# A change to a kernel

A Trainium2 kernel in raw Bass for eight cores. Each change is traced through the code before it is run; then its result is given, and at the end why.

## The inputs

From the reference program:

~~~python
D_MODEL = 1024
BATCH = 8
SEQ = 4096
DEPTH = 1
MLSTM_HEADS = 4
MLSTM_DIM = D_MODEL
MLSTM_HEAD_DIM = MLSTM_DIM // MLSTM_HEADS
MLSTM_CHUNK = 64
CONV_WIDTH = 3
SGU_DIM = D_MODEL
SGU_GROUPS = 8
SGU_GROUP_DIM = SGU_DIM // SGU_GROUPS
SGU_CHUNK = 128
FF_DIM = 4 * D_MODEL
N_BRANCH = 2
N_GATE_ROWS = 4
F_BIAS_LO = 3.0
F_BIAS_HI = 6.0
EPS = 1e-6
IN_SIZES = (2 * MLSTM_DIM, MLSTM_DIM, MLSTM_DIM, SGU_DIM, SGU_DIM, N_BRANCH * D_MODEL, N_GATE_ROWS * MLSTM_HEADS)
D_IN = 2 * MLSTM_DIM + MLSTM_DIM + MLSTM_DIM + SGU_DIM + SGU_DIM + N_BRANCH * D_MODEL + N_GATE_ROWS * MLSTM_HEADS
kernel_name = 'hybrid_mlstm_sgu_block'
def setup_inputs(seed: int = 0) -> dict:
    key = jax.random.key(seed)
    ks = jax.random.split(key, 20)
    D = D_MODEL
    H = MLSTM_HEADS
    nrm = jax.random.normal
    f32 = jnp.float32
    x = nrm(ks[0], (BATCH, SEQ, D), f32)
    c = nrm(ks[1], (BATCH, D), f32)
    w_ada = nrm(ks[2], (DEPTH, D, 6 * D), f32) * (0.5 * D ** -0.5)
    b_ada = 0.01 * nrm(ks[3], (DEPTH, 6 * D), f32)
    norm1_g = 1.0 + 0.01 * nrm(ks[4], (DEPTH, D), f32)
    norm2_g = 1.0 + 0.01 * nrm(ks[5], (DEPTH, D), f32)
    w_in = nrm(ks[6], (DEPTH, D, D_IN), f32) * D ** -0.5
    f_lin = jnp.linspace(F_BIAS_LO, F_BIAS_HI, H, dtype=f32)
    zeros_h = jnp.zeros((H,), f32)
    b_if = jnp.stack([zeros_h, f_lin, zeros_h, f_lin])[None] + 0.1 * nrm(ks[7], (DEPTH, N_GATE_ROWS, H), f32)
    conv_w = nrm(ks[8], (DEPTH, CONV_WIDTH, 2 * MLSTM_DIM), f32) * CONV_WIDTH ** -0.5
    conv_b = 0.01 * nrm(ks[9], (DEPTH, 2 * MLSTM_DIM), f32)
    mh_g = 1.0 + 0.01 * nrm(ks[10], (DEPTH, MLSTM_DIM), f32)
    ln_v_g = 1.0 + 0.01 * nrm(ks[11], (DEPTH, SGU_DIM), f32)
    ln_v_b = 0.01 * nrm(ks[12], (DEPTH, SGU_DIM), f32)
    w_s = nrm(ks[13], (DEPTH, SGU_GROUPS, SGU_CHUNK, SGU_CHUNK), f32) * SGU_CHUNK ** -0.5
    b_s = 1.0 + 0.1 * nrm(ks[14], (DEPTH, SGU_GROUPS, SGU_CHUNK), f32)
    w_out = nrm(ks[15], (DEPTH, D, D), f32) * D ** -0.5
    w1 = nrm(ks[16], (DEPTH, D, FF_DIM), f32) * D ** -0.5
    w2 = nrm(ks[17], (DEPTH, FF_DIM, D), f32) * FF_DIM ** -0.5
    normf_g = 1.0 + 0.01 * nrm(ks[18], (D,), f32)
    return {'x': x, 'c': c, 'w_ada': w_ada, 'b_ada': b_ada, 'norm1_g': norm1_g, 'norm2_g': norm2_g,
            'w_in': w_in, 'b_if': b_if, 'conv_w': conv_w, 'conv_b': conv_b, 'mh_g': mh_g,
            'ln_v_g': ln_v_g, 'ln_v_b': ln_v_b, 'w_s': w_s, 'b_s': b_s, 'w_out': w_out,
            'w1': w1, 'w2': w2, 'normf_g': normf_g}
~~~

## The kernel

This version passes the check below. Parts that the changes do not touch are left out, as marked.

~~~python
import numpy as np
import ml_dtypes
from contextlib import ExitStack
import concourse.bass as bass
import concourse.mybir as mybir
from concourse.bass_utils import run_bass_kernel_spmd
F32 = mybir.dt.float32
BF16 = mybir.dt.bfloat16
ALU = mybir.AluOpType
AF = mybir.ActivationFunctionType
D = 1024
S = 4096
NT = 32
DIN = 8208
EPS = 1e-6
ARENA_WORDS = 52992
ENGS = ["pe", "act", "dve", "pool", "sp"]
class Res:
    __slots__ = ("name", "lw", "rd")
    def __init__(self, name):
        self.name = name
        self.lw = None
        self.rd = []
class DSem:
    __slots__ = ("handle", "n", "last")
    def __init__(self, handle):
        self.handle = handle
        self.n = 0
        self.last = None
# ... lines 30 to 32 left out
SYNC_LAT = 0.35
class Sched:
    def __init__(self):
        self.all = []
        self.res = {}
        self.seg = 0
        self.by_rank = {0}
        self.lead = 0
        self.consts = []
    def R(self, *key):
        r = self.res.get(key)
        if r is None:
            r = Res(key)
            self.res[key] = r
        return r
# ... lines 48 to 69 left out
        def add(d, is_soft=False):
            if d is not None and d.seg == o.seg:
                deps[d.gid] = d
                (soft if is_soft else hard).add(d.gid)
# ... lines 74 to 110 left out
    def alias(self, old, new):
        prev = []
        for key in old:
            r = self.R(*key)
            prev += ([r.lw] if r.lw is not None else []) + r.rd
        prev = list({o.gid: o for o in prev}.values())
        for key in new:
            r = self.R(*key)
            assert r.lw is None, key
            r.rd = list({o.gid: o for o in r.rd + prev}.values())
    def barrier(self):
        self.seg += 1
# ... lines 123 to 228 left out
def build_program(debug=False):
    nc = bass.Bass("TRN2", target_bir_lowering=False)
    SCH = Sched()
    R = SCH.R
    def din(name, shape, dt=F32):
        return nc.dram_tensor(name, list(shape), dt, kind="ExternalInput").ap()
# ... lines 235 to 254 left out
    identb = din("identb", [128, 128], BF16)
    out = nc.dram_tensor("out", [S, D], F32, kind="ExternalOutput").ap()
    sk = "ExternalOutput" if debug else "Internal"
    mod_d = nc.dram_tensor("mod_d", [6 * D], F32, kind=sk).ap()
    mix_d = nc.dram_tensor("mix_d", [S, D], BF16, kind=sk).ap()
    hf_d = [nc.dram_tensor(f"hf{j}_d", [S, 256], F32, kind=sk).ap() for j in range(2)]
    wq_d = [nc.dram_tensor(f"wq{j}_d", [128, 8, 768], BF16, kind=sk).ap() for j in range(4)]
    wg_d = [nc.dram_tensor(f"wg{j}_d", [128, 8, 512], BF16, kind=sk).ap() for j in range(4)]
    mixa_d = nc.dram_tensor("mixa_d", [S, D], BF16, kind=sk).ap()
    w1_d = nc.dram_tensor("w1_d", [8, 128, 8, 512], BF16, kind=sk).ap()
    w2_d = nc.dram_tensor("w2_d", [8, 128, 4, 1024], BF16, kind=sk).ap()
    wo_d = nc.dram_tensor("wo_d", [2, 128, 8, 512], BF16, kind=sk).ap()
    es = ExitStack()
    with es:
        arena = es.enter_context(nc.sbuf_tensor("arena", [128, ARENA_WORDS], F32))
        ps_all = es.enter_context(nc.psum_tensor("ps", [128, 4096], F32))[:, :]
        banks = [ps_all[:, i * 512:(i + 1) * 512] for i in range(8)]
        esem = {e: es.enter_context(nc.semaphore(f"sem_{e}")) for e in ENGS}
        nsem = [0]
        def new_dsem():
            nsem[0] += 1
            return DSem(es.enter_context(nc.semaphore(f"dsem{nsem[0]}")))
        ptr = [0]
        regions = []
        def alloc(shape, dt=F32, res=(), at=None):
            n = 1
            for s_ in shape[1:]:
                n *= s_
            nb = (n * (4 if dt == F32 else 2) + 31) // 32 * 32
            if at is None:
                off = ptr[0]
                ptr[0] += nb
            else:
                off = at
            assert off + nb <= ARENA_WORDS * 4, ("arena overflow", off + nb)
            keys = [k if isinstance(k, tuple) else (k,) for k in res]
            old = []
            for r in regions:
                if r[0] < off + nb and off < r[1]:
                    assert r[2] and keys, ("no owner", shape, r)
                    old += r[2]
            regions.append((off, off + nb, keys))
            if old:
                SCH.alias(old, keys)
            ap = arena[:, off // 4:(off + nb) // 4]
            if dt != F32:
                ap = ap.bitcast(dt)
            ap = ap[:, 0:n]
            if len(shape) == 3:
                ap = ap.rearrange("p (a b) -> p a b", a=shape[1], b=shape[2])
            return ap
        def bank_bf(i):
            return banks[i][:, :].bitcast(BF16)
        def PB(i):
            return R("bank", i)
        def nfree(ap):
            n = 1
            for s_ in ap.shape[1:]:
                n *= s_
            return n
        def E(eng, fn, reads=(), writes=(), occ=0.3):
            return SCH.op(eng, fn, reads, writes, occ=occ)
        def DMA(q, o_ap, i_ap, reads, writes, sem, pace=(), **kw):
            if q == "pool" and sem is None:
                sem = new_dsem()
            nbytes = nfree(o_ap) * o_ap.shape[0] * (4 if o_ap.dtype == F32 else 2)
            return SCH.op(q, lambda e, o_ap=o_ap, i_ap=i_ap, kw=kw: e.dma_start(out=o_ap, in_=i_ap, **kw),
                          reads, writes, dsem=sem, pace=pace, occ=0.4 if q == "sp" else 0.9, lat=3.0 + nbytes / (280e3 if q == 'sp' else 100e3))
        def MMG(items, reads, writes, share=1):
            def fn(e, items=items):
                ins = None
                for (o_, l_, r_, st, sp) in items:
                    ins = e.matmul(o_, l_, r_, start=st, stop=sp)
                return ins
            t = 0.0
            for (o_, l_, r_, st, sp) in items:
                t += max(64, nfree(r_)) * 0.000417 * (4 if l_.dtype == F32 else 1) + 0.0025
            t /= share
            return SCH.op("pe", fn, reads, writes, occ=t, lat=t + 0.15)
        def TRG(items, reads, writes):
            def fn(e, items=items):
                ins = None
                for (o_, i_) in items:
                    ins = e.transpose(o_, i_, ident)
                return ins
            t = 0.065 * len(items)
            return SCH.op("pe", fn, reads, writes, occ=t, lat=t + 0.15)
        def ACTF(o_, i_, func, reads, writes, eng="act", **kw):
            t = 0.17 + nfree(o_) * 0.000833 + (0.19 if "accum_out" in kw else 0.0)
            t += 0.093 * sum(not isinstance(kw.get(n_, 1.0), float) for n_ in ("scale", "bias"))
            return SCH.op("act", lambda e, o_=o_, i_=i_, func=func, kw=kw: e.activation(o_, i_, func, **kw),
                          reads, writes, occ=t)
        def vcost(eng, o_):
            if eng == "dve":
                return 0.16 if nfree(o_) < 16 else 0.18 + nfree(o_) * 0.00104
            return 0.15 + nfree(o_) * 0.0022
        def TS(eng, o_, i_, s1, s2, op0, op1, reads, writes):
            t = vcost(eng, o_) if eng == "dve" else 0.2 + nfree(o_) * 0.0012
            if op1 is None:
                return E(eng, lambda e, o_=o_, i_=i_: e.tensor_scalar(o_, i_, s1, None, op0), reads, writes, t)
            return E(eng, lambda e, o_=o_, i_=i_: e.tensor_scalar(o_, i_, s1, s2, op0, op1), reads, writes, t)
        def TT(eng, o_, a_, b_, op, reads, writes):
            return E(eng, lambda e, o_=o_, a_=a_, b_=b_, op=op: e.tensor_tensor(o_, a_, b_, op), reads, writes,
                     0.6 if op == ALU.pow else vcost(eng, o_))
        def STT(o_, a_, sc, b_, op0, op1, reads, writes):
            return E("dve", lambda e, o_=o_, a_=a_, sc=sc, b_=b_, op0=op0, op1=op1:
                     e.scalar_tensor_tensor(o_, a_, sc, b_, op0, op1), reads, writes, vcost("dve", o_))
        def RSTD(ve_ap, out_ap, r_in, r_out):
            return TT("pool", out_ap, ve_ap, neghalf[:, 0:1], ALU.pow, [r_in, RC], [r_out])
        RC = R("consts")
# ... lines 365 to 379 left out
        cws = alloc([128, 48], res=[("const", 5), "consts"])
# ... lines 381 to 384 left out
        def load_const(n):
            DMA("sp", consts[n][0], consts[n][1], [], [R("const", n)], new_dsem())
# ... lines 387 to 392 left out
        hT4 = hT.rearrange("p (b k n) -> p b k n", b=8, k=8)
        def hTt(kc, i):
            return hT4[:, i // 4, kc, (i % 4) * 128:(i % 4 + 1) * 128]
        base_persist = ptr[0]
        def RH(i):
            return R("hT", i)
        def RMOD(n):
            return [R("mod_d", n + m, j) for m in range(2) for j in range(4)]
# ... lines 401 to 415 left out
        G = alloc([128, 32, 16], F32, ["gates"])
# ... lines 417 to 421 left out
        NXB = 3
# ... lines 423 to 434 left out
        def load_x(i):
            DMA("sp", xb[i % NXB], x[i * 128:(i + 1) * 128, :], [], [R("xb", i % NXB)], xsem[i % NXB])
        load_const(0)
        for kc in range(8):
            DMA("sp", wad[kc], w_ada[kc * 128:(kc + 1) * 128, 0:2048], [], [R("wad", kc)], wasem[kc])
        load_const(1)
        for j in range(4):
            DMA("sp", bada[32 * j:32 * j + 1, :], b_ada[0:1, j * 512:(j + 1) * 512], [], [R("bada", j)], new_dsem())
        load_x(0)
        DMA("sp", n1s, n1gb, [], [R("lgs")], new_dsem())
        load_const(2)
        ACTF(cact, cB, AF.Silu, [R("const", 0)], [R("cact")])
        for kc in range(8):
            MMG([(banks[0][32 * j:32 * j + 1, 0:512], cact[:, kc:kc + 1], wad[kc][:, j * 512:(j + 1) * 512], kc == 0, kc == 7)
                 for j in range(4)], [R("cact"), R("wad", kc)], [PB(0)], share=3)
        for kc in range(8):
            DMA("sp", wad[kc], w_in[kc * 128:(kc + 1) * 128, 4096:6144], [], [R("wad", kc)], wasem[kc])
# ... lines 452 to 463 left out
        DMA("sp", lgs, lngb, [R("B1b"), R("A1b"), R("wad", 3)], [R("lgs")], new_dsem())
        DMA("sp", lbs, lnbb, [], [R("lbs")], new_dsem())
        def cast_uv(kc):
            for m in range(2):
                o_ = wsgu4[:, 2 * m:2 * m + 2, kc, :]
                i_ = wad[kc][:, m * 1024:(m + 1) * 1024].rearrange("p (g n) -> p g n", g=2)
                w_ = [R("wsgu", 2 * m, kc), R("wsgu", 2 * m + 1, kc)]
                if m == 0:
                    ACTF(o_, i_, AF.Copy, [R("wad", kc)], w_)
                else:
                    E("dve", lambda e, o_=o_, i_=i_: e.tensor_copy(o_, i_), [R("wad", kc)], w_, 0.75)
        def load_m(n):
            DMA("sp", wad[n].rearrange("p (k n) -> p k n", k=2), w_in[n * 256:(n + 1) * 256, 7168:8192].rearrange("(kc p) n -> p kc n", p=128),
                [], [R("wad", n)], wasem[n])
        def cast_m(n):
            for j in range(2):
                kc = 2 * n + j
                o_ = wsgu4[:, 4:6, kc, :]
                i_ = wad[n][:, j * 1024:(j + 1) * 1024].rearrange("p (g n) -> p g n", g=2)
                w_ = [R("wsgu", 4, kc), R("wsgu", 5, kc)]
                if j == 0:
                    ACTF(o_, i_, AF.Copy, [R("wad", n)], w_)
                else:
                    E("dve", lambda e, o_=o_, i_=i_: e.tensor_copy(o_, i_), [R("wad", n)], w_, 0.75)
        def norm1_a(i):
            k3 = i % NXB
            ACTF(junk, xb[k3], AF.Square, [R("xb", k3)], [R("junk"), R("ss", i)], accum_out=ss[:, i:i + 1])
            TS("dve", ss[:, 32 + i:33 + i], ss[:, i:i + 1], 1.0 / D, EPS, ALU.mult, ALU.add, [R("ss", i)], [R("ve", i)])
            RSTD(ss[:, 32 + i:33 + i], ss[:, i:i + 1], R("ve", i), R("rs", i))
        def norm1_b(i):
            k3, k2 = i % NXB, i % 2
            e = "dve" if i == 0 else "pool"
            ACTF(xb[k3], xb[k3], AF.Copy, [R("xb", k3), R("rs", i)], [R("xb", k3)], scale=ss[:, i:i + 1])
            TT(e, xb[k3], xb[k3], A1b, ALU.mult, [R("xb", k3), R("A1b")], [R("xb", k3)])
            TT(e, xh[k2], xb[k3], B1b, ALU.add, [R("xb", k3), R("B1b")], [R("xh", k2)])
        def norm1_t(i):
            k2 = i % 2
            TRG([(bank_bf(7)[:, kc * 128:(kc + 1) * 128], xh[k2][:, kc * 128:(kc + 1) * 128]) for kc in range(8)],
                [R("xh", k2), RC], [PB(7)])
            ACTF(hT4[:, i // 4, :, (i % 4) * 128:(i % 4 + 1) * 128], bank_bf(7).rearrange("p (a b) -> p a b", a=8, b=128), AF.Copy,
                 [PB(7)], [RH(i)])
        norm1_a(0)
        norm1_a(1)
        norm1_b(0)
        norm1_t(0)
        for kc in range(8):
# ... lines 510 to 522 left out
        SCH.alias([("wad", 6), ("wad", 7)], [("wst",)])
        mxb_sem = [new_dsem() for _ in range(2)]
        TS("dve", wss, wss, 0.5, None, ALU.mult, None, [R("wss")], [R("wss")])
        TS("dve", bh, bss, 0.5, None, ALU.mult, None, [RC], [R("bh")])
        head_casts = []
        for kind, h in (("q", 0), ("g", 0), ("q", 1), ("q", 2), ("g", 1), ("q", 3), ("g", 2), ("g", 3)):
            gs_ = new_dsem()
            for j in range(3 if kind == "q" else 2):
                for m in range(4):
                    head_casts.append((kind, h, j, m, gs_))
        def cast_next(after):
            if not head_casts:
                return False
            kind, h, j, m, gs_ = head_casts.pop(0)
            if kind == "q":
                dst, c0, rr = wq_d[h][:, 2 * m:2 * m + 2, j * 256:(j + 1) * 256], (0, 1024, 2048)[j] + h * 256, R("wq_d", h, j, m)
            else:
                dst, c0, rr = wg_d[h][:, 2 * m:2 * m + 2, j * 256:(j + 1) * 256], (3072, 6144)[j] + h * 256, R("wg_d", h, j, m)
            DMA("pool", dst, w_in[m * 256:(m + 1) * 256, c0:c0 + 256].rearrange("(kc p) n -> p kc n", p=128), [], [rr], gs_, pace=after)
            return True
        wst_sem = new_dsem()
        b2sem = [new_dsem() for _ in range(4)]
        rowsem = [new_dsem() for _ in range(4)]
        def mod_load(n):
            c0 = 2048 + n * 512
            DMA("sp", wst, w_ada[:, c0:c0 + 512].rearrange("(kc p) n -> p kc n", p=128), [R("ss", 3 + 3 * n)], [R("wst")], wst_sem)
            for j in range(4):
                DMA("sp", bada[32 * j:32 * j + 1, 0:128], b_ada[0:1, c0 + j * 128:c0 + (j + 1) * 128], [], [R("bada", j)], b2sem[j])
        def mod_part(n):
            c0 = 2048 + n * 512
            MMG([(banks[6][32 * j:32 * j + 1, 0:128], cact[:, kc:kc + 1], wst[:, kc, j * 128:(j + 1) * 128], kc == 0, kc == 7)
                 for kc in range(8) for j in range(4)], [R("cact"), R("wst")], [PB(6)], share=3)
            for j in range(4):
                pr = slice(32 * j, 32 * j + 1)
                TT("dve", row[pr, 0:128], banks[6][pr, 0:128], bada[pr, 0:128], ALU.add,
                   [PB(6), R("bada", j)], [R("row", j)])
                DMA("sp", mod_d[c0 + j * 128:c0 + (j + 1) * 128].rearrange("(o n) -> o n", o=1), row[pr, 0:128],
                    [R("row", j)], [R("mod_d", n, j)], rowsem[j])
        def RM(i):
            return R("mix_d", i)
        RG = R("gates")
        def p2_proj(i, gs=(2, 3, 0, 1, 4, 5)):
            for g in gs:
                MMG([(banks[g][:, 0:512], hTt(kc, i), wsgu4[:, g, kc, :],
                      kc == 0, kc == 7) for kc in range(8)], [RH(i)] + [R("wsgu", g, kc) for kc in range(8)], [PB(g)])
        def p2_gates(i):
            MMG([(banks[6][:, 0:16], hTt(kc, i), wg[:, kc, :], kc == 0, kc == 7)
                 for kc in range(8)], [RH(i), R("wg")], [PB(6)])
            TT("dve", G[:, i, :], banks[6][:, 0:16], bifs[:, i * 16:(i + 1) * 16], ALU.add, [PB(6), RC], [RG])
        for kc in range(8):
# ... lines 573 to 625 left out
            DMA("sp", mix_d[i * 128:(i + 1) * 128, :], vn[k], [R("vn", k)], [RM(i)], mxb_sem[k])
        ptr[0] = base_a
        gsc = {nm: alloc([128, 128], F32, [("gsc", nm)]) for nm in ["uF", "sF", "uB", "sB"]}
        wvi = alloc([128, 256], F32, ["wvi"])
        base_heads = ptr[0]
        SPf = alloc([128, 128], F32, ["SPf"], at=base_persist)
        SPb = alloc([128, 128], F32, ["SPb"], at=base_persist + 512)
        tmpe = alloc([128, 128], F32, ["tmpe"], at=base_persist + 1024)
        for (SPx, c0, key) in [(SPf, 4, "SPf"), (SPb, 12, "SPb")]:
            ACTF(tmpe.rearrange("p (a b) -> p a b", a=32, b=4), G[:, :, c0:c0 + 4], AF.Exp, [RG], [R("tmpe")], scale=-1.0)
            ACTF(SPx, tmpe, AF.Ln, [R("tmpe")], [R(key)], bias=1.0)
        MMG([(banks[1][:, 0:128], maskF, SPf, True, True)], [R("SPf"), RC], [PB(1)])
        MMG([(banks[1][:, 128:256], maskB, SPb, True, True)], [R("SPb"), RC], [PB(1)])
        MMG([(banks[1][:, 256:384], ones, SPf, True, True)], [R("SPf"), RC], [PB(1)])
        MMG([(banks[1][:, 384:512], ones, SPb, True, True)], [R("SPb"), RC], [PB(1)])
        for nm, c0 in (("sF", 256), ("sB", 384)):
            ACTF(gsc[nm], banks[1][:, c0:c0 + 128], AF.Exp, [PB(1)], [R("gsc", nm)], scale=-1.0)
        for nm, c0, g0 in (("uF", 0, 0), ("uB", 128, 8)):
            TT("dve", tmpe.rearrange("p (a b) -> p a b", a=32, b=4), banks[1][:, c0:c0 + 128].rearrange("p (a b) -> p a b", a=32, b=4),
               G[:, :, g0:g0 + 4], ALU.add, [PB(1), RG], [R("tmpe")])
            ACTF(gsc[nm], tmpe, AF.Exp, [R("tmpe")], [R("gsc", nm)])
        for ci, nm in enumerate(["F", "B"]):
            ACTF(wvi[:, ci * 128:(ci + 1) * 128], banks[1][:, ci * 128:(ci + 1) * 128], AF.Exp, [PB(1)], [R("wvi")])
        for nm in ["uF", "uB"]:
            TS("dve", gsc[nm], gsc[nm], 1.0 / 16.0, None, ALU.mult, None, [R("gsc", nm)], [R("gsc", nm)])
        NS = 10
        qS, ktS, vS, pS = [None] * NS, [None] * NS, {"B": [None] * NS}, {"B": [None] * NS}
        def slot_alloc(s_):
            qS[s_] = alloc([128, 2, 512], BF16, [("q", s_, j) for j in range(2)])
            ktS[s_] = alloc([128, 4, 256], BF16, [("kt", s_)])
            vS["B"][s_] = alloc([128, 4, 258], BF16, [("v", "B", s_, j) for j in range(2)])
            pS["B"][s_] = alloc([128, 4, 128], BF16, [("P", "B", s_)])
        ptr[0] = base_b
        wqkv = alloc([128, 8, 768], BF16, ["wqkv"])
        kTb = [alloc([128, 2, 512], BF16, [("kT", k, j) for j in range(2)]) for k in range(2)]
        ptr[0] = base_heads
        vS["F"] = [alloc([128, 4, 258], BF16, [("v", "F", k, j) for j in range(2)]) for k in range(2)]
        pS["F"] = [alloc([128, 4, 128], BF16, [("P", "F", k)]) for k in range(2)]
        acc = [alloc([128, 512], F32, [("acc", k)]) for k in range(3)]
        halo = alloc([128, 64], F32, [("halo", c_) for c_ in range(4)]).rearrange("p (c b n) -> p c b n", c=4, b=8)
        slot_alloc(0)
        tg = [alloc([128, 512], F32, [("tg", k)]) for k in range(2)]
        mxo = [alloc([128, 256], BF16, [("mxo", k)]) for k in range(2)]
        assert ptr[0] <= base_b, (ptr[0], base_b)
        ptr[0] = ARENA_WORDS * 4 - 2048
        hs = [alloc([128, 256], F32, [("hs", k)]) for k in range(2)]
        ptr[0] = base_persist
        wqkv_sem = new_dsem()
        Chat, Cbf = {}, {}
        for d_ in "FB":
            Chat[d_] = alloc([128, 2, 257], F32, [("Chat", d_)])
            Cbf[d_] = [alloc([128, 2, 258], BF16, [("Cbf", d_, p)]) for p in range(2)]
        hfo = [alloc([128, 256], F32, [("hfo", k)]) for k in range(2)]
        hfo_sem = [new_dsem() for _ in range(2)]
        hfi = [alloc([128, 256], F32, [("hfi", k)]) for k in range(3)]
        hfi_sem = [new_dsem() for _ in range(3)]
        y2 = [alloc([128, 256], F32, [("y2", k)]) for k in range(2)]
        mxo_sem = [new_dsem() for _ in range(2)]
        mhs = [alloc([128, 256], F32, [("mhs", k)]) for k in range(2)]
        mhs_sem = [new_dsem() for _ in range(2)]
        NSM = 8
        sml = alloc([128, NSM * 8], F32, [(nm, m) for nm in ("sml", "sq") for m in range(NSM)])
        wog = alloc([128, 8, 512], BF16, ["wog"])
        wog_sem = new_dsem()
        for s_ in range(1, NS):
            slot_alloc(s_)
        assert ptr[0] <= base_a, (ptr[0], base_a)
        E("pool", lambda e: e.memset(halo, 0.0), [], [R("halo", c_) for c_ in range(4)])
        def RHF(hh_, i):
            return R("hf_d", hh_ % 2, i)
        def load_qkv(h):
            DMA("sp", wqkv, wq_d[h], [R("wq_d", h, j, m) for j in range(3) for m in range(4)], [R("wqkv")], wqkv_sem)
        def load_og(h):
            DMA("sp", wog, wg_d[h], [R("wg_d", h, j, m) for j in range(2) for m in range(4)], [R("wog")], wog_sem)
            DMA("sp", mhs[h % 2], mhgb[:, h * 256:(h + 1) * 256], [], [R("mhs", h % 2)], mhs_sem[h % 2])
        free_slots = list(range(NS))
        slot_of = {}
        BQ = [0, 1]
        BV, BOG, BN, BD = 2, 3, {"F": 4, "B": 5}, 6
        qctr = [0]
        def conv_w(h, ct):
            return (0 if ct < 2 else 8) + h * 2 + (ct % 2)
        def halo_part(h):
            for ct in range(4):
                MMG([(banks[BV][:, ct * 14:(ct + 1) * 14].rearrange("p (b n) -> p b n", b=7), wqkv[:, kc, ct * 128:(ct + 1) * 128],
                      hT[:, 511 + kc * 512:511 + kc * 512 + 28672].rearrange("p (b n) -> p b n", n=4096)[:, :, 0:3586:3585], kc == 0, kc == 7)
                     for kc in range(8)], [RH(i) for i in range(NT)] + [R("wqkv")], [PB(BV)])
            zz = banks[BV][:, 0:56].rearrange("p (c b n) -> p c b n", c=4, b=7)
            for ct in range(4):
                cti = conv_w(h, ct)
                TS("dve", halo[:, ct, 1:8, 0], zz[:, ct, :, 0], cws[:, cti * 3:cti * 3 + 1], None, ALU.mult, None,
                   [PB(BV), RC], [R("halo", ct)])
                TS("dve", halo[:, ct, 0:7, 1], zz[:, ct, :, 1], cws[:, cti * 3 + 2:cti * 3 + 3], None, ALU.mult, None,
                   [PB(BV), RC], [R("halo", ct)])
        def prep_qk(h, b, ct):
            sl = slot_of[(h, b)]
            bk = BQ[qctr[0] % 2]
            a = qctr[0] % 3
            qctr[0] += 1
            cti = conv_w(h, ct)
            ac = acc[a]
            RA = R("acc", a)
            z = banks[bk]
            MMG([(z[:, 0:512], wqkv[:, kc, ct * 128:(ct + 1) * 128], hT4[:, b, kc, :], kc == 0, kc == 7)
                 for kc in range(8)], [RH(4 * b + j) for j in range(4)] + [R("wqkv")], [PB(bk)])
            ACTF(ac, z[:, 0:512], AF.Copy, [PB(bk), RC], [RA], scale=cws[:, cti * 3 + 1:cti * 3 + 2])
            STT(ac[:, 1:512], z[:, 0:511], cws[:, cti * 3:cti * 3 + 1], ac[:, 1:512], ALU.mult, ALU.add, [PB(bk), RA, RC], [RA])
            STT(ac[:, 0:511], z[:, 1:512], cws[:, cti * 3 + 2:cti * 3 + 3], ac[:, 0:511], ALU.mult, ALU.add, [PB(bk), RA, RC], [RA])
            TT("dve", ac[:, 0:512:511], ac[:, 0:512:511], halo[:, ct, b, :], ALU.add, [RA, R("halo", ct)], [RA])
            if ct < 2:
                ACTF(qS[sl][:, ct, :], ac, AF.Silu, [RA, RC], [R("q", sl, ct)], bias=cbs[:, cti:cti + 1])
            else:
                ACTF(kTb[b % 2][:, ct - 2, :], ac, AF.Silu, [RA, RC], [R("kT", b % 2, ct - 2)], bias=cbs[:, cti:cti + 1])
        def prep_v(h, b, pr):
            sl = slot_of[(h, b)]
            for j in range(2):
                i = 4 * b + 2 * pr + j
                MMG([(banks[BV][:, j * 256:(j + 1) * 256], hTt(kc, i), wqkv[:, kc, 512:768],
                      kc == 0, kc == 7) for kc in range(8)], [RH(i), R("wqkv")], [PB(BV)])
            i0 = 4 * b + 2 * pr
            v3 = banks[BV].rearrange("p (a b) -> p a b", a=2)
            uF2 = gsc["uF"][:, i0 * 4 + h:i0 * 4 + h + 5:4]
            TT("dve", vS["F"][b % 2][:, 2 * pr:2 * pr + 2, 0:256], v3, uF2.unsqueeze(2).to_broadcast([128, 2, 256]), ALU.mult,
               [PB(BV), R("gsc", "uF")], [R("v", "F", b % 2, pr)])
            for j in range(2):
                c_ = (i0 + j) * 4 + h
                ACTF(vS["B"][sl][:, 2 * pr + j, 0:256], banks[BV][:, j * 256:(j + 1) * 256], AF.Copy, [PB(BV), R("gsc", "uB")],
                     [R("v", "B", sl, pr)], scale=gsc["uB"][:, c_:c_ + 1])
        def prep_s(h, b):
            sl = slot_of[(h, b)]
            c0 = 4 * b * 4 + h
            for nm, k_ in (("F", b % 2), ("B", sl)):
                E("pool", lambda e, o_=vS[nm][k_][:, :, 256], i_=gsc["u" + nm][:, c0:c0 + 13:4]: e.tensor_copy(o_, i_),
                  [R("gsc", "u" + nm)], [R("v", nm, k_, 0), R("v", nm, k_, 1)], 0.2)
            kT = kTb[b % 2]
            rk = [R("kT", b % 2, 0), R("kT", b % 2, 1)]
            MMG([(banks[BV][:, c_ * 128:(c_ + 1) * 128], kT[:, j, c_ * 128:(c_ + 1) * 128], qS[sl][:, j, c_ * 128:(c_ + 1) * 128],
                  j == 0, j == 1) for c_ in range(4) for j in range(2)], rk + [R("q", sl, 0), R("q", sl, 1)], [PB(BV)])
            s3 = banks[BV].rearrange("p (a b) -> p a b", a=4)
            for nm, k_, msk in (("F", b % 2, maskF), ("B", sl, maskB)):
                TT("dve", pS[nm][k_], s3, msk.unsqueeze(1).to_broadcast([128, 4, 128]), ALU.mult, [PB(BV), RC],
                   [R("P", nm, k_)])
            TRG([(bank_bf(BV)[:, c_ * 256 + j * 128:c_ * 256 + (j + 1) * 128], kT[:, j, c_ * 128:(c_ + 1) * 128])
                 for c_ in range(4) for j in range(2)], rk + [RC], [PB(BV)])
            ACTF(ktS[sl].rearrange("p a b -> p (a b)"), bank_bf(BV), AF.Copy, [PB(BV)], [R("kt", sl)])
        def prep_part(h, b, m):
            if m == 0:
                if b == 0:
                    load_qkv(h)
                    halo_part(h)
                slot_of[(h, b)] = free_slots.pop(0)
                prep_qk(h, b, 0)
                prep_qk(h, b, 2)
            elif m == 1:
                prep_qk(h, b, 1)
                prep_v(h, b, 0)
            elif m == 2:
                prep_qk(h, b, 3)
                prep_v(h, b, 1)
            else:
                prep_s(h, b)
        parity = {"F": 0, "B": 0}
        def recur(dirn, h, i):
            b, c_ = i // 4, i % 4
            sl = slot_of[(h, b)]
            k_ = b % 2 if dirn == "F" else sl
            first = i == (0 if dirn == "F" else NT - 1)
            last = i == (NT - 1 if dirn == "F" else 0)
            nb = BN[dirn]
            q = qS[sl][:, :, c_ * 128:(c_ + 1) * 128]
            v = vS[dirn][k_][:, c_, 0:257]
            rv = R("v", dirn, k_, c_ // 2)
            rq = [R("q", sl, 0), R("q", sl, 1)]
            p = parity[dirn] % 2
            cb = Cbf[dirn][p]
            items = []
            if not first:
                items += [(banks[nb][:, 0:257], q[:, j, :], cb[:, j, 0:257], j == 0, False) for j in range(2)]
            items += [(banks[nb][:, 0:257], pS[dirn][k_][:, c_, :], v, first, True)]
            MMG(items, rq + [R("Cbf", dirn, p), R("P", dirn, k_), rv], [PB(nb)])
            if last:
                return
            MMG([(banks[BD + j][:, 0:257], ktS[sl][:, c_, j * 128:(j + 1) * 128], v, True, True) for j in range(2)],
                [R("kt", sl), rv], [PB(BD), PB(BD + 1)])
            dC = ps_all[:, BD * 512:(BD + 2) * 512].rearrange("p (a b) -> p a b", a=2)[:, :, 0:257]
            RCh = R("Chat", dirn)
# ... lines 812 to 825 left out
        def chunk_pair(hF, iF, hB, iB):
# ... lines 827 to 830 left out
            RSM = R("sml", t % NSM)
            if hF is not None:
                recur("F", hF, iF)
            if hB is not None:
                bsl = slice(iB * 128, (iB + 1) * 128)
                k3 = t % 3
                DMA("sp", hfi[k3], hf_d[hB % 2][bsl, :], [RHF(hB, iB)], [R("hfi", k3)], hfi_sem[k3])
# ... lines 838 to 840 left out
                RT = R("tg", k2)
# ... lines 842 to 866 left out
                DMA("sp", hf_d[hF % 2][fsl, :], hfo[k2], [R("hfo", k2)], [RHF(hF, iF)], hfo_sem[k2])
# ... lines 868 to 876 left out
                DMA("sp", mixa_d[bsl, hB * 256:(hB + 1) * 256], mxo[k2], [R("mxo", k2)], [R("mixa_d", iB, hB)], mxo_sem[k2])
# ... lines 878 to 890 left out
        for hF in range(5):
            if 1 < hF:
                load_og(hF - 1)
            for k in range(8):
                nxt = hF * 8 + k + 1
                for m in range(4):
                    i = 4 * k + m
                    chunk_pair(hF if hF < 4 else None, i, hF - 1 if hF > 0 else None, NT - 1 - i)
                    if nxt < len(blocks):
                        prep_part(blocks[nxt][0], blocks[nxt][1], m)
                    pace = [R("sml", (pctr[0] - 1) % NSM)]
                    if not cast_next(pace) and pctr[0] % 2 and casts:
                        dst, src, rr = casts.pop(0)
                        DMA("pool", dst, src, [], [rr], None, pace=pace)
                if hF > 0:
                    free_slots.append(slot_of[(hF - 1, 7 - k)])
                if nxt == 5:
                    load_og(0)
        assert not casts and not head_casts
        when = [9] * (ARENA_WORDS // 8)
        def freed(keys, t):
            for r in regions:
                if r[2] and all(k in keys for k in r[2]):
                    for u in range(r[0] // 32, r[1] // 32):
                        when[u] = t
        now = {("wqkv",), ("halo", 0)} | {("kT", k, j) for k in range(2) for j in range(2)} | {("acc", k) for k in range(3)}
        now |= {("v", "F", k, j) for k in range(2) for j in range(2)} | {("P", "F", k) for k in range(2)}
        now |= {("Chat", "F"), ("Cbf", "F", 0), ("Cbf", "F", 1), ("hfo", 0), ("hfo", 1)} | {("halo", c_) for c_ in range(4)}
        for s_ in range(NS):
            now |= {("q", s_, 0), ("q", s_, 1), ("kt", s_), ("v", "B", s_, 0), ("v", "B", s_, 1), ("P", "B", s_)}
        freed(now, 0)
        for k in range(8):
            s_ = slot_of[(3, 7 - k)]
            freed({("q", s_, 0), ("q", s_, 1), ("kt", s_), ("v", "B", s_, 0), ("v", "B", s_, 1), ("P", "B", s_)}, k + 1)
            freed({("hT", 4 * (7 - k) + j) for j in range(4)}, k + 1)
        for u in range(base_ffn // 32):
            when[u] = 99
        def place(shape, dt, res):
# ... lines 929 to 933 left out
            for o_ in range(base_ffn // 32, len(when) - nu + 1):
                m = max(when[o_:o_ + nu])
                if m < 99 and (best is None or m < best[0]):
                    best = (m, o_)
            assert best is not None, ("no room", shape)
# ... lines 939 to 941 left out
        NG = S // 256
# ... lines 943 to 945 left out
        def place_w1(c, parts):
            w = 8 // parts
            pieces_ = [place([128, w, 512], BF16, [("w1s", c, m)]) for m in range(parts)]
            w1s[c] = [(pieces_[kc // w], kc % w, kc // w) for kc in range(8)]
            w1p[c] = pieces_
        def place_w2(c, parts):
            w = 4 // parts
            pieces_ = [place([128, w, 1024], BF16, [("w2s", c, m)]) for m in range(parts)]
            w2s[c] = [(pieces_[f // w], f % w, f // w) for f in range(4)]
            w2p[c] = pieces_
# ... lines 956 to 986 left out
        def load_group(g):
            kg = g % 2
            for s_ in range(2):
                i = 2 * g + s_
                ts_ = slice(i * 128, (i + 1) * 128)
                DMA("sp", mxi[s_], mix_d[ts_, :], [RM(i)], [R("mxi", s_)], mxi_sem[s_])
                DMA("sp", h2t, mixa_d[ts_, :], [R("mixa_d", i, hh_) for hh_ in range(4)], [R("h2t")], mai_sem)
                DMA("sp", xg[kg][s_], x[ts_, :], [], [R("xg", kg, s_)], xg_sem[kg][s_])
                TT("dve", mxi[s_], mxi[s_], h2t, ALU.add, [R("mxi", s_), R("h2t")], [R("mxi", s_)])
        def mix_tr(g, s_):
            TRG([(bank_bf(2)[:, kc * 128:(kc + 1) * 128], mxi[s_][:, kc * 128:(kc + 1) * 128]) for kc in range(8)],
                [R("mxi", s_), RC], [PB(2)])
            ACTF(mT[:, :, s_ * 128:(s_ + 1) * 128], bank_bf(2).rearrange("p (a b) -> p a b", a=8, b=128), AF.Copy,
                 [PB(2)], [R("mT", s_)])
        def mix_out(g, s_, hh):
            cs = slice(hh * 512, (hh + 1) * 512)
            MMG([(banks[2][:, 0:512], mT[:, kc, s_ * 128:(s_ + 1) * 128], wos[hh][:, kc, :], kc == 0, kc == 7)
                 for kc in range(8)], [R("mT", s_), R("wos", hh)], [PB(2)])
            TT("dve", tf[s_][:, cs], banks[2][:, :], g1s[:, cs], ALU.mult, [PB(2), R("g1s")], [R("tf", s_, hh)])
        def resid(g, s_):
            kg = g % 2
            so = ((2 * g + s_) % 32) * 8
            RX = R("xg", kg, s_)
            TT("pool", xg[kg][s_], tf[s_], xg[kg][s_], ALU.add, [R("tf", s_, 0), R("tf", s_, 1), RX], [RX])
            ACTF(h2t, xg[kg][s_], AF.Square, [RX], [R("h2t"), R("s4", so)], accum_out=sm4[:, so:so + 1])
            TS("dve", sm4[:, so + 1:so + 2], sm4[:, so:so + 1], 1.0 / D, EPS, ALU.mult, ALU.add, [R("s4", so)], [R("v4", so)])
            RSTD(sm4[:, so + 1:so + 2], sm4[:, so + 2:so + 3], R("v4", so), R("r4", so))
            TS("dve", h2t, xg[kg][s_], sm4[:, so + 2:so + 3], None, ALU.mult, None, [RX, R("r4", so)], [R("h2t")])
        def h2_tr(g, s_):
            kg = g % 2
            TRG([(bank_bf(2)[:, kc * 128:(kc + 1) * 128], h2t[:, kc * 128:(kc + 1) * 128]) for kc in range(8)],
                [R("h2t"), RC], [PB(2)])
        def h2_ev(g, s_, kcs):
            kg = g % 2
            for kc in kcs:
                o_, i_ = h2T[kg][:, kc, s_ * 128:(s_ + 1) * 128], bank_bf(2)[:, kc * 128:(kc + 1) * 128]
                if kc < 4:
                    ACTF(o_, i_, AF.Identity, [PB(2), R("A2p"), R("B2p")], [R("h2T", kg, s_, kc)],
                         scale=A2p[:, kc:kc + 1], bias=B2p[:, kc:kc + 1])
                else:
                    TS("dve", o_, i_, A2p[:, kc:kc + 1], B2p[:, kc:kc + 1], ALU.mult, ALU.add,
                       [PB(2), R("A2p"), R("B2p")], [R("h2T", kg, s_, kc)])
        fctr = [0]
        order_g = list(range(NG - 1, -1, -1))
        def ffn1(g, ft):
            c3 = fctr[0] % 3
            bk = (0, 1, 3)[c3] if fctr[0] >= 4 else fctr[0] % 2
            fctr[0] += 1
            b4 = ft % 4
            kg = g % 2
            MMG([(banks[bk][:, 0:256], w1s[ft // 4][kc][0][:, w1s[ft // 4][kc][1], (ft % 4) * 128:(ft % 4 + 1) * 128], h2T[kg][:, kc, :], kc == 0, kc == 7)
                 for kc in range(8)], [R("h2T", kg, s_, kc) for s_ in range(2) for kc in range(8)] + [R("w1s", ft // 4, m) for m in range(len(w1p[ft // 4]))], [PB(bk)])
            ACTF(sq4[c3], banks[bk][:, 0:256], AF.Square, [PB(bk)], [R("sq4", c3)])
            STT(fT[b4], banks[bk][:, 0:256], 0.0, sq4[c3], ALU.is_gt, ALU.mult, [PB(bk), R("sq4", c3)], [R("fT", b4)])
        def ffn2(g, ft):
            bk = ft % 4
            for s_ in range(2):
                for hh in range(2):
                    ob_ = 4 + s_ * 2 + hh
                    MMG([(banks[ob_][:, 0:512], fT[bk][:, s_ * 128:(s_ + 1) * 128], w2s[ft // 4][ft % 4][0][:, w2s[ft // 4][ft % 4][1], hh * 512:(hh + 1) * 512],
                          ft == 0, ft == 31)], [R("fT", bk), R("w2s", ft // 4, w2s[ft // 4][ft % 4][2])], [PB(ob_)])
        def evac(g):
            for hh in range(2):
                cs = slice(hh * 512, (hh + 1) * 512)
                TT("dve", tf[0][:, cs], banks[4 + hh][:, :], g2s[:, cs], ALU.mult, [PB(4 + hh), R("g2s")], [R("tf", 0, hh)])
                ACTF(tf[1][:, cs], banks[6 + hh][:, :], AF.Copy, [PB(6 + hh)], [R("tf", 1, hh)])
        def final(g):
            kg = g % 2
            for s_ in range(2):
# ... lines 1056 to 1058 left out
                RX = R("xg", kg, s_)
# ... lines 1060 to 1068 left out
                out_ops.append(DMA("sp", out[ts_, :], tf[s_], rt, [R("out", i)], ob_sem[s_]))
        g0 = order_g[0]
        load_group(g0)
        DMA("sp", wos[0], wo_d[0], [R("wo_d", 0, m) for m in range(2)], [R("wos", 0)], wosem[0])
        DMA("sp", wos[1], wo_d[1], [R("wo_d", 1, m) for m in range(2)], [R("wos", 1)], wosem[1])
        DMA("sp", g1s, mod_d[2048:3072].partition_broadcast(128), RMOD(0), [R("g1s")], gsem[0])
        DMA("sp", A2p, mod_d[4096:5120].rearrange("(c p) -> p c", p=128), RMOD(4), [R("A2p")], gsem[1],
            allow_slow_non_contiguous=True)
        DMA("sp", B2p, mod_d[3072:4096].rearrange("(c p) -> p c", p=128), RMOD(2), [R("B2p")], gsem[2],
            allow_slow_non_contiguous=True)
# ... lines 1079 to 1082 left out
                DMA("sp", p_, w1_d[c][:, m * w:(m + 1) * w, :], [R("w1_d", c, m_) for m_ in range(2)], [R("w1s", c, m)], new_dsem())
            for m, p_ in enumerate(w2p[c]):
                w = 4 // len(w2p[c])
                DMA("sp", p_, w2_d[c][:, m * w:(m + 1) * w, :], [R("w2_d", c, m_) for m_ in range(2)], [R("w2s", c, m)], new_dsem())
        DMA("sp", g2s, mod_d[5120:6144].partition_broadcast(128), RMOD(6), [R("g2s")], gsem[3])
        DMA("sp", nfs, nfgb, [], [R("nfs")], gsem[4])
        def p4_steps(g):
            st = {1: [lambda: load_group(g)], 6: [lambda: mix_tr(g, 0)], 8: [lambda: mix_tr(g, 1)],
                  10: [lambda: mix_out(g, 0, 0)], 11: [lambda: mix_out(g, 0, 1)],
                  12: [lambda: resid(g, 0), lambda: mix_out(g, 1, 0)], 13: [lambda: mix_out(g, 1, 1)],
                  17: [lambda: h2_tr(g, 0), lambda: resid(g, 1)], 23: [lambda: h2_tr(g, 1)]}
            for s_ in range(2):
                for kc in range(0, 8, 2):
                    st.setdefault(17 + 6 * s_ + kc // 2, []).append(lambda s_=s_, kc=kc: h2_ev(g, s_, [kc, kc + 1]))
            return st
# ... lines 1098 to 1147 left out
        def _(h):
            replay("pe", h)
        @block.scalar
        def _(h):
            replay("act", h)
        @block.vector
        def _(h):
            replay("dve", h)
        @block.gpsimd
        def _(h):
            replay("pool", h)
        @block.sync
        def _(h):
            replay("sp", h)
# ... lines 1162 to 1165 left out
    def bc(v):
        return np.ascontiguousarray(np.broadcast_to(np.asarray(v, f).reshape(1, -1), (128, v.size)))
# ... lines 1168 to 1197 left out
def kernel(**inputs):
    inputs = {k: np.asarray(v) for k, v in inputs.items()}
    nc = build_program()
    in_maps = [host_inputs(b, **inputs) for b in range(8)]
    res = run_bass_kernel_spmd(nc, in_maps, core_ids=list(range(8)))
    return np.stack([np.asarray(r["out"], dtype=np.float32) for r in res.results], axis=0)
~~~

## The check

Each version is built for the chip and then run in the instruction-level simulator with its race detector on. The run must end, and the outputs must be finite and agree with the reference within bounds. A version can fail by a data race, a semaphore race, a deadlock, NaN or inf, wrong values, a read of memory that it has not written, or a refusal by the build. The simulator fills memory that was never written with NaN and refuses most reads of bytes that still belong to an earlier tile.

## Change 1, to the kernel above

~~~diff
--- before.py
+++ after.py
@@ -258,7 +258,7 @@
     mod_d = nc.dram_tensor("mod_d", [6 * D], F32, kind=sk).ap()
     mix_d = nc.dram_tensor("mix_d", [S, D], BF16, kind=sk).ap()
     hf_d = [nc.dram_tensor(f"hf{j}_d", [S, 256], F32, kind=sk).ap() for j in range(2)]
-    wq_d = [nc.dram_tensor(f"wq{j}_d", [128, 8, 768], BF16, kind=sk).ap() for j in range(4)]
+    wq_d = [nc.dram_tensor(f"wq{j}_d", [3, 128, 8, 256], BF16, kind=sk).ap() for j in range(4)]
     wg_d = [nc.dram_tensor(f"wg{j}_d", [128, 8, 512], BF16, kind=sk).ap() for j in range(4)]
     mixa_d = nc.dram_tensor("mixa_d", [S, D], BF16, kind=sk).ap()
     w1_d = nc.dram_tensor("w1_d", [8, 128, 8, 512], BF16, kind=sk).ap()
@@ -535,7 +535,7 @@
                 return False
             kind, h, j, m, gs_ = head_casts.pop(0)
             if kind == "q":
-                dst, c0, rr = wq_d[h][:, 2 * m:2 * m + 2, j * 256:(j + 1) * 256], (0, 1024, 2048)[j] + h * 256, R("wq_d", h, j, m)
+                dst, c0, rr = wq_d[h][j][:, 2 * m:2 * m + 2, :], (0, 1024, 2048)[j] + h * 256, R("wq_d", h, j, m)
             else:
                 dst, c0, rr = wg_d[h][:, 2 * m:2 * m + 2, j * 256:(j + 1) * 256], (3072, 6144)[j] + h * 256, R("wg_d", h, j, m)
             DMA("pool", dst, w_in[m * 256:(m + 1) * 256, c0:c0 + 256].rearrange("(kc p) n -> p kc n", p=128), [], [rr], gs_, pace=after)
@@ -656,7 +656,7 @@
             vS["B"][s_] = alloc([128, 4, 258], BF16, [("v", "B", s_, j) for j in range(2)])
             pS["B"][s_] = alloc([128, 4, 128], BF16, [("P", "B", s_)])
         ptr[0] = base_b
-        wqkv = alloc([128, 8, 768], BF16, ["wqkv"])
+        wqkv = [alloc([128, 8, 256], BF16, [("wqkv", p_)]) for p_ in range(3)]
         kTb = [alloc([128, 2, 512], BF16, [("kT", k, j) for j in range(2)]) for k in range(2)]
         ptr[0] = base_heads
         vS["F"] = [alloc([128, 4, 258], BF16, [("v", "F", k, j) for j in range(2)]) for k in range(2)]
@@ -670,7 +670,7 @@
         ptr[0] = ARENA_WORDS * 4 - 2048
         hs = [alloc([128, 256], F32, [("hs", k)]) for k in range(2)]
         ptr[0] = base_persist
-        wqkv_sem = new_dsem()
+        wqkv_sem = [new_dsem() for _ in range(3)]
         Chat, Cbf = {}, {}
         for d_ in "FB":
             Chat[d_] = alloc([128, 2, 257], F32, [("Chat", d_)])
@@ -694,7 +694,8 @@
         def RHF(hh_, i):
             return R("hf_d", hh_ % 2, i)
         def load_qkv(h):
-            DMA("sp", wqkv, wq_d[h], [R("wq_d", h, j, m) for j in range(3) for m in range(4)], [R("wqkv")], wqkv_sem)
+            for p_ in range(3):
+                DMA("sp", wqkv[p_], wq_d[h][p_], [R("wq_d", h, p_, m) for m in range(4)], [R("wqkv", p_)], wqkv_sem[p_])
         def load_og(h):
             DMA("sp", wog, wg_d[h], [R("wg_d", h, j, m) for j in range(2) for m in range(4)], [R("wog")], wog_sem)
             DMA("sp", mhs[h % 2], mhgb[:, h * 256:(h + 1) * 256], [], [R("mhs", h % 2)], mhs_sem[h % 2])
@@ -705,17 +706,18 @@
         qctr = [0]
         def conv_w(h, ct):
             return (0 if ct < 2 else 8) + h * 2 + (ct % 2)
-        def halo_part(h):
-            for ct in range(4):
-                MMG([(banks[BV][:, ct * 14:(ct + 1) * 14].rearrange("p (b n) -> p b n", b=7), wqkv[:, kc, ct * 128:(ct + 1) * 128],
+        def halo_part(h, p_):
+            for c_ in range(2):
+                MMG([(banks[BV][:, c_ * 14:(c_ + 1) * 14].rearrange("p (b n) -> p b n", b=7), wqkv[p_][:, kc, c_ * 128:(c_ + 1) * 128],
                       hT[:, 511 + kc * 512:511 + kc * 512 + 28672].rearrange("p (b n) -> p b n", n=4096)[:, :, 0:3586:3585], kc == 0, kc == 7)
-                     for kc in range(8)], [RH(i) for i in range(NT)] + [R("wqkv")], [PB(BV)])
-            zz = banks[BV][:, 0:56].rearrange("p (c b n) -> p c b n", c=4, b=7)
-            for ct in range(4):
+                     for kc in range(8)], [RH(i) for i in range(NT)] + [R("wqkv", p_)], [PB(BV)])
+            zz = banks[BV][:, 0:28].rearrange("p (c b n) -> p c b n", c=2, b=7)
+            for c_ in range(2):
+                ct = 2 * p_ + c_
                 cti = conv_w(h, ct)
-                TS("dve", halo[:, ct, 1:8, 0], zz[:, ct, :, 0], cws[:, cti * 3:cti * 3 + 1], None, ALU.mult, None,
+                TS("dve", halo[:, ct, 1:8, 0], zz[:, c_, :, 0], cws[:, cti * 3:cti * 3 + 1], None, ALU.mult, None,
                    [PB(BV), RC], [R("halo", ct)])
-                TS("dve", halo[:, ct, 0:7, 1], zz[:, ct, :, 1], cws[:, cti * 3 + 2:cti * 3 + 3], None, ALU.mult, None,
+                TS("dve", halo[:, ct, 0:7, 1], zz[:, c_, :, 1], cws[:, cti * 3 + 2:cti * 3 + 3], None, ALU.mult, None,
                    [PB(BV), RC], [R("halo", ct)])
         def prep_qk(h, b, ct):
             sl = slot_of[(h, b)]
@@ -726,8 +728,8 @@
             ac = acc[a]
             RA = R("acc", a)
             z = banks[bk]
-            MMG([(z[:, 0:512], wqkv[:, kc, ct * 128:(ct + 1) * 128], hT4[:, b, kc, :], kc == 0, kc == 7)
-                 for kc in range(8)], [RH(4 * b + j) for j in range(4)] + [R("wqkv")], [PB(bk)])
+            MMG([(z[:, 0:512], wqkv[ct // 2][:, kc, (ct % 2) * 128:(ct % 2 + 1) * 128], hT4[:, b, kc, :], kc == 0, kc == 7)
+                 for kc in range(8)], [RH(4 * b + j) for j in range(4)] + [R("wqkv", ct // 2)], [PB(bk)])
             ACTF(ac, z[:, 0:512], AF.Copy, [PB(bk), RC], [RA], scale=cws[:, cti * 3 + 1:cti * 3 + 2])
             STT(ac[:, 1:512], z[:, 0:511], cws[:, cti * 3:cti * 3 + 1], ac[:, 1:512], ALU.mult, ALU.add, [PB(bk), RA, RC], [RA])
             STT(ac[:, 0:511], z[:, 1:512], cws[:, cti * 3 + 2:cti * 3 + 3], ac[:, 0:511], ALU.mult, ALU.add, [PB(bk), RA, RC], [RA])
@@ -740,8 +742,8 @@
             sl = slot_of[(h, b)]
             for j in range(2):
                 i = 4 * b + 2 * pr + j
-                MMG([(banks[BV][:, j * 256:(j + 1) * 256], hTt(kc, i), wqkv[:, kc, 512:768],
-                      kc == 0, kc == 7) for kc in range(8)], [RH(i), R("wqkv")], [PB(BV)])
+                MMG([(banks[BV][:, j * 256:(j + 1) * 256], hTt(kc, i), wqkv[2][:, kc, :],
+                      kc == 0, kc == 7) for kc in range(8)], [RH(i), R("wqkv", 2)], [PB(BV)])
             i0 = 4 * b + 2 * pr
             v3 = banks[BV].rearrange("p (a b) -> p a b", a=2)
             uF2 = gsc["uF"][:, i0 * 4 + h:i0 * 4 + h + 5:4]
@@ -772,12 +774,14 @@
             if m == 0:
                 if b == 0:
                     load_qkv(h)
-                    halo_part(h)
+                    halo_part(h, 0)
                 slot_of[(h, b)] = free_slots.pop(0)
                 prep_qk(h, b, 0)
+                prep_qk(h, b, 1)
+            elif m == 1:
+                if b == 0:
+                    halo_part(h, 1)
                 prep_qk(h, b, 2)
-            elif m == 1:
-                prep_qk(h, b, 1)
                 prep_v(h, b, 0)
             elif m == 2:
                 prep_qk(h, b, 3)
@@ -913,7 +917,7 @@
                 if r[2] and all(k in keys for k in r[2]):
                     for u in range(r[0] // 32, r[1] // 32):
                         when[u] = t
-        now = {("wqkv",), ("halo", 0)} | {("kT", k, j) for k in range(2) for j in range(2)} | {("acc", k) for k in range(3)}
+        now = {("wqkv", p_) for p_ in range(3)} | {("kT", k, j) for k in range(2) for j in range(2)} | {("acc", k) for k in range(3)}
         now |= {("v", "F", k, j) for k in range(2) for j in range(2)} | {("P", "F", k) for k in range(2)}
         now |= {("Chat", "F"), ("Cbf", "F", 0), ("Cbf", "F", 1), ("hfo", 0), ("hfo", 1)} | {("halo", c_) for c_ in range(4)}
         for s_ in range(NS):
~~~

### Trace

1. The diff, in order.
 - `wq_d[h]` goes from [128, 8, 768] to [3, 128, 8, 256] BF16 in DRAM.
 - `cast_next` writes `wq_d[h][j][:, 2*m:2*m+2, :]`; source, key `("wq_d", h, j, m)` and semaphore `gs_` stay.
 - `wqkv` becomes three tiles [128, 8, 256] with keys `("wqkv", 0..2)`.
 - `wqkv_sem` becomes three semaphores.
 - `load_qkv` issues three DMAs on SP; DMA `p_` reads only keys `("wq_d", h, p_, m)`, m = 0..3.
 - `halo_part(h, p_)` handles two conv tiles, in `banks[2][:, 0:28]`.
 - `prep_qk` and `prep_v` index the new tiles.
 - `prep_part` runs ct 0, 1 at m = 0, and ct 2 at m = 1 after `halo_part(h, 1)`.
 - `now` names the three new keys and drops a duplicate `("halo", 0)`.

2. DRAM shapes. The destination of one cast is [128, 2, 256]. The source, 256 rows by 256 columns rearranged with p = 128, is also [128, 2, 256]. F32 to BF16 is a cast, and the Trainium skill's DMA page allows that only from GpSimd; `DMA("pool", ...)` keeps it there. For h = 0, j = 2, m = 3 the write covers `wq_d[0][2][:, 6:8, :]`. Over m = 0..3 all eight kc planes of each third are written. The load `wq_d[h][p_]` is [128, 8, 256] into [128, 8, 256]. Shapes agree.

3. SBUF. The old tile takes 8*768*2 = 12288 B. Each new one takes 8*256*2 = 4096 B, a multiple of 32, and three give 12288 B. `kTb` therefore starts where it did. `alloc` calls `SCH.alias(old, keys)` for each new key before any load has written it, so `assert r.lw is None` holds. Later `freed` tests `all(k in keys for k in r[2])`; each new region has one key, and all three are in `now`. The halo region has four keys, all added by the later printed line, so dropping `("halo", 0)` changes nothing.

4. Operand indices. Old column `ct * 128` in 768 becomes tile `ct // 2`, column `(ct % 2) * 128`: ct = 0 gives tile 0 at 0, ct = 1 tile 0 at 128, ct = 2 tile 1 at 0, ct = 3 tile 1 at 128. The former V columns 512:768 are `wqkv[2][:, kc, :]`, N = 256. The q columns (c0 = 0), k columns (1024) and v columns (2048) land in thirds 0, 1 and 2. Values are the same.

5. Could a halo be used before it is written? At h, b = 0, m = 0, `halo_part(h, 0)` writes ct 0 and 1, then `prep_qk` 0 and 1 read them. At m = 1, `halo_part(h, 1)` gives ct = 2 + c_, so 2 and 3, ahead of `prep_qk(h, b, 2)`. The m = 2 step reads ct 3. The previous head's last reads at b = 7 carry `R("halo", ct)`, the key that the new write names. Block b = 0 column 0 and b = 7 column 1 keep the memset zero. That closes the halo order.

6. PSUM bank 2. The c_ = 0 chain uses columns 0:14 and finishes with kc = 7 before the c_ = 1 chain starts on 14:28. The second start clears written-bits over the bank, but the first chain needs no more accumulation and its data stays. `zz` with c = 2, b = 7, n = 2 covers 28 columns. The second `halo_part` rewrites bank 2 under `PB(BV)` before `prep_v` uses it, and the DVE reads name the same key. No bank conflict appears there.

7. Q/K buffers. The order is now ct 0, 1, 2, 3. Banks come from `qctr % 2` and `acc` from `qctr % 3`, each under its resource key. `prep_s` at m = 3 needs `q` 0, 1 and `kT` 0, 1, all written by m = 2. Closed.

8. SBUF reload for head h + 1: DMA `p_` writes key `("wqkv", p_)` after the last matmuls that name it. Each of the three semaphores belongs to one tile, so successive loads on one are separated by those reads. These increments are safe.

9. What do the new waits on the cast semaphore mean? In `head_casts`, `gs_ = new_dsem()` stands outside the j and m loops, so for kind "q" twelve casts share one semaphore. With 16 per DMA, j = 0 ends at 16, 32, 48, 64, j = 1 at 128 and j = 2 at 192. Before the change the single load named all twelve keys, so its wait was for 192, the full total, which only all twelve can meet. Now the first load names j = 0 only, a wait for 64; the second waits for 128; the third for 192.

10. Are casts 5 to 12 ordered after the completion of casts 1 to 4? Each writes its own key, reads nothing tracked (`[]`), and has no shared SBUF buffer. `pace=after` names the progress of other work (in the printed call `R("sml", ...)`, progress of a chunk pair), not the previous cast. All come from Pool, and issue order is not completion order. The Trainium skill's page "DMA: Bandwidth & Descriptors" says that with two DMAs in flight on one semaphore an intermediate threshold can pass before the earlier one has landed, because the later one's engines fill the count. Increments of casts 5 to 12 can thus meet the wait for 64, and casts 9 to 12 the wait for 128.

11. Other shared semaphores for comparison: `rowsem[j]` steps through n, but the next `TT` into `row` must follow the DMA that reads it; `mxo_sem`, `hfo_sem` and `xsem` are likewise separated by their buffer. The `gs_` group has no such buffer. `load_og` still names all eight keys of its group, total 128.

12. Could the scheduler close it? `DSem` has a field `last`, and `add` has an `is_soft` form. Whether a DMA waits for the completion of `dsem.last`, or is only kept in issue order, stands in left-out lines. If it waits, the twelve casts are serial and 64 and 128 are exact. No printed line supplies that wait.

13. Weighing: shapes, space, aliasing, halo order and PSUM hold. The one exposed place is the partial wait on `gs_` in `load_qkv`, at 64 and 128 of 192. On the printed lines it should be reported as a semaphore race, with a possible early read of `wq_d` behind it. The unseen use of `last` leaves a real chance of a pass.

Verdict before the run: it fails with a semaphore race (chance of passing: 42 in 100).

### Result

The version failed with a semaphore race.

~~~text
SemaphoreRace: SP (I-32197) waits for semaphore $135 dsem31 >= 64, which can be met by Pool (I-29430) (incremented it to 16), Pool (I-29443) (incremented it to 32), Pool (I-29459) (incremented it to 48), Pool (I-29468) (incremented it to 64) and also by Pool (I-29512) (incremented it to 144), Pool (I-29523) (incremented it to 160), Pool (I-29534) (incremented it to 176), Pool (I-29545) (incremented it to 192): on hardware the wait may pass after either.
~~~

## Trying a fix

Steps 9 and 10 found it: dsem31 is one group's `gs_`, SP's I-32197 a load of third 0 at 64, and Pool's 144 to 192 the j = 2 casts. Naming all twelve keys makes every load wait for 192, without new semaphores.

~~~diff
--- before.py
+++ after.py
@@ -696,5 +696,5 @@
         def load_qkv(h):
             for p_ in range(3):
-                DMA("sp", wqkv[p_], wq_d[h][p_], [R("wq_d", h, p_, m) for m in range(4)], [R("wqkv", p_)], wqkv_sem[p_])
+                DMA("sp", wqkv[p_], wq_d[h][p_], [R("wq_d", h, j, m) for j in range(3) for m in range(4)], [R("wqkv", p_)], wqkv_sem[p_])
         def load_og(h):
             DMA("sp", wog, wg_d[h], [R("wg_d", h, j, m) for j in range(2) for m in range(4)], [R("wog")], wog_sem)
~~~

Each load now waits for 192, the whole of its group's total, so no uncounted increment remains on `gs_`; the same line mends the wait for 128 and the other heads. The three tiles, their separate reload semaphores and the split halo stay; only the wait for a third's own casts goes. No semaphore or byte is added. The remaining risk is a second fault in the reordered halo or tile indices, which steps 4 to 6 make unlikely. Chance of passing: 92 in 100.

The patched version passed the check.

The run confirms that the loads pass once each asks for all twelve casts; the patched version was not run on a chip. The patch removes the fault but adds more order than needed: loads 0 and 1 also wait for thirds that they do not read, so the wait for a third's own casts is given up. The three tiles and the split halo stay. One semaphore per third at `gs_ = new_dsem()` is another place to mend.

## Why change 1 failed

By the Trainium skill's page "DMA: Bandwidth & Descriptors", only a full total tells which of the unordered DMAs on one semaphore have landed, since each engine counts on its own. Before the change the single load asked for the full total of its group. A chip could go wrong too: SP could load stale `wq_d` bytes into `wqkv[0]` (not run).

The trace in hindsight. Steps 9 and 10 decided it. Step 10 lets casts 5 to 12 meet the first wait; the message names only casts 9 to 12, and the printed code does not show why casts 5 to 8 are absent. The second load's partial wait was not reported, so that race stays likely; the patched version has no partial wait left in `load_qkv`. Step 12 rested on left-out lines, the use of `last`; the message settles that the listed later casts were ordered neither after this wait nor after the four casts that it counted. Step 11 named no second fault: `load_og` asked for its group's full total.

To carry over. When one load is split into several that each name fewer producers, compare each new wait with the full total of the semaphore those producing DMAs share. A wait below the total is safe only where every increment that it does not count is ordered after the wait or after the increments that it counts; otherwise it does not tell which DMAs have landed.
